# A change to a kernel

A Trainium2 kernel in Tile. Each change is traced through the code before it is run; then its result is given, and at the end why.

## The inputs

From the reference program:

~~~python
D_MODEL = 2048
BATCH = 1
SEQ = 512
DEPTH = 1
CTX_LEN = 256
GRID_W = 64
D_MIX = D_MODEL
GLA_HEADS = 4
GLA_DK = 128
GLA_DV = 256
GLA_KW = GLA_HEADS * GLA_DK
GLA_VW = GLA_HEADS * GLA_DV
GATE_RANK = 16
GATE_NORM = 16.0
CHUNK = 64
CONV_W = D_MIX - GLA_VW
CONV_K = 3
FFN_HIDDEN = -(-8 * D_MODEL // (3 * 256)) * 256
IN_COLS = 2 * GLA_KW + 2 * GLA_VW + 2 * GATE_RANK + 3 * CONV_W
EPS = 1e-6
kernel_name = "hymba_style_gla_shortconv_flow_block"
_drawn_inputs = setup_inputs
def setup_inputs(seed: int = 0) -> dict:
    key = jax.random.key(seed)
    ks = jax.random.split(key, 24)
    nrm = lambda k, shape, s: jax.random.normal(k, shape, jnp.float32) * s
    D, L = D_MODEL, DEPTH
    return {
        "x": nrm(ks[0], (BATCH, SEQ, D), 1.0),
        "c": nrm(ks[1], (BATCH, D), 1.0),
        "ctx": nrm(ks[2], (BATCH, CTX_LEN, D), 1.0),
        "c_ctx": nrm(ks[3], (D,), 1.0),
        "w_mod": nrm(ks[4], (L, D, 6 * D), 0.5 * D ** -0.5),
        "b_mod": nrm(ks[5], (L, 6 * D), 0.01),
        "norm1_g": 1.0 + nrm(ks[6], (L, D), 0.05),
        "norm2_g": 1.0 + nrm(ks[7], (L, D), 0.05),
        "w_in": nrm(ks[8], (L, D, IN_COLS), D ** -0.5),
        "w_gate_f": nrm(ks[9], (L, GATE_RANK, GLA_KW), GATE_RANK ** -0.5),
        "b_gate_f": nrm(ks[10], (L, GLA_KW), 0.1),
        "w_gate_b": nrm(ks[11], (L, GATE_RANK, GLA_KW), GATE_RANK ** -0.5),
        "b_gate_b": nrm(ks[12], (L, GLA_KW), 0.1),
        "gla_norm_g": 1.0 + nrm(ks[13], (L, GLA_DV), 0.05),
        "conv_w": nrm(ks[14], (L, CONV_K, CONV_W), CONV_K ** -0.5),
        "w_out": nrm(ks[15], (L, D_MIX, D), D_MIX ** -0.5),
        "w_ffn_gate": nrm(ks[16], (L, D, FFN_HIDDEN), D ** -0.5),
        "w_ffn_up": nrm(ks[17], (L, D, FFN_HIDDEN), D ** -0.5),
        "w_ffn_down": nrm(ks[18], (L, FFN_HIDDEN, D), FFN_HIDDEN ** -0.5),
        "final_g": 1.0 + nrm(ks[19], (D,), 0.05),
    }
def setup_inputs(seed=0):
    import zlib
    import numpy as np
    out = dict(_drawn_inputs(seed))
    spreads = {}
    factors = {'ctx': 3.25,
     'c_ctx': 4.959,
     'b_mod': 3.826,
     'norm2_g': 3.762,
     'w_gate_f': 3.641,
     'b_gate_f': 8.0,
     'w_gate_b': 3.18,
     'b_gate_b': 8.0,
     'gla_norm_g': 7.403}
    for name, (base, spread) in spreads.items():
        noise = np.random.default_rng([zlib.crc32(name.encode()), seed]).standard_normal(out[name].shape)
        drawn = base * np.exp(spread * noise) if base else spread * noise
        out[name] = __import__('jax').numpy.asarray(drawn.astype(out[name].dtype))
    for name, factor in factors.items():
        out[name] = (out[name] * factor).astype(out[name].dtype)
    return out
~~~

## The kernel

This version passes the check below. Parts that the changes do not touch are left out, as marked.

~~~python
from contextlib import ExitStack
import concourse.bass as bass
import concourse.tile as tile
from concourse import mybir
from concourse._compat import with_exitstack
F32 = mybir.dt.float32
F32R = mybir.dt.float32r
U8 = mybir.dt.uint8
AF = mybir.ActivationFunctionType
ALU = mybir.AluOpType
P = 128
D = 2048
KD = D // P
SEQ = 512
CTX = 256
NX = SEQ // P
NCT = CTX // P
HEADS = 4
DK = 128
DV = 256
CHUNK = 64
GRID_W = 64
CONV_T = 8
FFN = 5632
HT = FFN // P
HALF = SEQ // 2
NB = 512
# ... lines 28 to 33 stand in the diff
C_G1, C_G2, C_BMOD, C_GLA, C_CONV = 0, 16, 32, 128, 130
NCOLS = 154
B_ID, B_ONE = range(2)
B_TRIF, B_TRIB, B_SUFF, B_SUFB, B_MF, B_MB, B_ONE16, B_SELX, B_SELC = range(9)
NID, NBLK = 2, 9
S_SEL, S_QUAD = 0, 2
NSM = 34
@with_exitstack
def tile_hybrid_block(
    ctx: ExitStack,
    tc: tile.TileContext,
    xT, cT, xr, ccol, crow, fgrow, cid, cst, sm, cols, gates,
    wsc, wsh, wm2, wk, wv, wl, wq, wg, wc, wo, wu, wd,
    out,
):
    nc = tc.nc
# ... lines 50 to 57 stand in the diff
        return xpool.tile([P, SEQ], dtype, tag="t", name="big")
    def bank(name="bank"):
        return pspool.tile([P, 512], F32, tag="g", name=name, bufs=5)
    def abank(name="abank"):
        return pspool.tile([P, 512], F32, tag="a", name=name, bufs=3)
    def banks6():
        return [abank("acc6") for _ in range(3)] + [bank("acc6") for _ in range(3)]
    def mm(o, l, r, start, stop):
        nc.tensor.matmul(o, l, r, start=start, stop=stop, skip_group_check=True)
    def mm3(o, l, r, start, stop):
        mm(o, l[1], r[0], start, False)
        mm(o, l[0], r[1], False, False)
        mm(o, l[0], r[0], False, stop)
    def sl(pair, *idx):
        return pair[0][idx], pair[1][idx]
    def split(hi, lo, src, eng=None):
        nc.scalar.copy(hi, src)
        (eng or nc.vector).tensor_tensor(lo, src, hi, op=ALU.subtract)
    def split_scaled(hi, lo, src, scale):
        nc.scalar.activation(hi, src, AF.Copy, scale=scale)
        nc.vector.scalar_tensor_tensor(lo, src, scale, hi.bitcast(F32), op0=ALU.mult, op1=ALU.subtract)
    def split_shifted(hi, lo, src, shift):
        nc.scalar.activation(hi, src, AF.Identity, bias=shift)
        nc.vector.scalar_tensor_tensor(lo, src, shift, hi.bitcast(F32), op0=ALU.add, op1=ALU.subtract)
    def load_raw(src):
        n = src.shape[-1]
        r = wpool.tile([P, 1024], F32, tag="raw", name="raw", bufs=4)
        nc.sync.dma_start(r[:, :n], src)
        return r[:, :n]
    def load_w(src, k, eng=None):
        r = load_raw(src)
        n = r.shape[-1]
        hi = wpool.tile([P, 1024], F32R, tag="whi", name="whi", bufs=3)
        lo = wpool.tile([P, 1024], F32R, tag="wlo", name="wlo", bufs=3)
        split(hi[:, :n], lo[:, :n], r, eng)
        return (hi[:, :n].rearrange("p (k n) -> p k n", k=k),
                lo[:, :n].rearrange("p (k n) -> p k n", k=k))
# ... lines 95 to 98 left out
    def rsqrt_of_sum(pool, s, scale, n):
        ms = pool.tile([P, n], F32, tag="rs_m", name="rs_m", bufs=2)
        t = pool.tile([P, n], F32, tag="rs_t", name="rs_t", bufs=2)
        r = pool.tile([P, n], F32, tag="rs_r", name="rs_r", bufs=2)
        nc.vector.tensor_scalar(ms, s, scale, EPS, op0=ALU.mult, op1=ALU.add)
        nc.scalar.activation(t, ms, AF.Sqrt)
        nc.vector.reciprocal(r, t)
        nc.vector.tensor_tensor(t, r, r, op=ALU.mult)
        nc.vector.tensor_tensor(t, t, ms, op=ALU.mult)
        nc.vector.tensor_scalar(t, t, -0.5, 1.5, op0=ALU.mult, op1=ALU.add)
        nc.vector.tensor_tensor(r, r, t, op=ALU.mult)
        return r
    def row_bcast(ps, pool, r):
        for tt in range(r.shape[-1]):
# ... lines 113 to 126 left out
    ident, ones, one16 = cidt[:, B_ID, :], cidt[:, B_ONE, :], cstt[:, B_ONE16, :]
    onecol = cidt[:, B_ONE, 0:1]
    selt = smt[:, S_SEL : S_SEL + 2]
    es_hc = ExitStack()
    hcpool = es_hc.enter_context(tc.tile_pool(name="hcpool", bufs=1, side="right"))
    ccolt = hcpool.tile([P, KD, 2], F32, name="ccolt")
    silsh = hcpool.tile([P, 2, KD, 32], F32, tag="lg", name="silsh")
    sil, shs = silsh[:, 0], silsh[:, 1]
    bsc1 = hcpool.tile([P, KD], F32, name="bsc1")
# ... lines 136 to 138 left out
    nc.scalar.activation(sil[:, 0, 2:4], sil[:, 0, 2:4], AF.Silu)
    nc.scalar.activation(sil[:, :, 0:2], ccolt, AF.Silu)
    def mod_cols(src, c0, n):
        pm = bank("pm")
        w = n * P
        nk = SEQ // w
        for k0 in range(0, KD, nk):
            r = big().rearrange("p (k n) -> p k n", n=w)
            nc.sync.dma_start(r, src[k0 : k0 + nk, :, c0 * P : c0 * P + w].rearrange("k p n -> p k n"))
            for kk in range(nk):
# ... lines 149 to 151 left out
        if src is wsc and c0 == 0:
            nc.sync.dma_start(smt, sm)
            nc.sync.dma_start(colt, cols)
            nc.vector.tensor_scalar(bsc1, colt[:, C_BMOD + KD : C_BMOD + 2 * KD], 1.0, None, op0=ALU.add)
            wk0.append(load_w(wk[0], 2))
        tm = hcpool.tile([P, 512], F32, tag="tm", name="tm", bufs=1)
        nc.scalar.copy(tm[:, :w], pm[:, :w])
        pc = bank("pc")
# ... lines 160 to 163 left out
    saccx, saccc = big(), big()[:, :CTX]
    sc_at, sc_n = {0: 1, 1: 1, 2: 2, 4: 2, 6: 2, 8: 2, 10: 2, 12: 2, 14: 2}, {}
    def scaled_chunk(i):
        if i in sc_at:
            pcs = mod_cols(wsc, i, sc_at[i])
            for c in range(sc_at[i]):
                gx = hcpool.tile([P, 2], F32, tag="gx", name="gx", bufs=4)
                nc.vector.tensor_scalar(gx, pcs[:, 2 * c : 2 * c + 2], bsc1[:, i + c : i + c + 1], col(C_G1 + i + c),
                                        op0=ALU.add, op1=ALU.mult)
                sc_n[i + c] = gx
        gx = sc_n[i]
        xt = big()
        nc.sync.dma_start(xt, xT[:, i, :])
        ct = big()[:, :CTX]
# ... lines 178 to 184 stand in the diff
            split_scaled(hi, lo, src, gx[:, q : q + 1])
            dst.append((hi, lo))
            if i == 0:
                nc.scalar.activation(acc, src, AF.Square)
            else:
                sq = hcpool.tile([P, n], F32, tag=f"sq{q}", name="sq", bufs=2)
                nc.scalar.activation(sq, src, AF.Square)
                nc.gpsimd.tensor_tensor(acc, acc, sq, op=ALU.add)
    accs = banks6()
    acck, accc = accs[:HEADS], accs[HEADS:]
    scaled_chunk(0)
    for i in range(KD):
        if i % 2 == 0:
            wkp = load_w(wk[i // 2], 2) if i else wk0[0]
        if i + 1 < KD:
            scaled_chunk(i + 1)
        for h in range(HEADS):
            mm3(acck[h], sl(wkp, ALL, i % 2, slice(h * P, h * P + P)), hx[i], i == 0, i == KD - 1)
        for tt in range(NCT):
            mm3(accc[tt], sl(hc[i], ALL, slice(tt * P, tt * P + P)), sl(wkp, ALL, i % 2), i == 0, i == KD - 1)
# ... lines 205 to 208 left out
        for tt in range(NX):
            nc.gpsimd.tensor_copy(maskt[:, d, tt * P : tt * P + P], cstt[:, B_MF + d, :])
    kT, kc = [], []
    for h in range(HEADS):
        kT.append(big())
        (nc.scalar.copy if h % 2 else nc.vector.tensor_copy)(kT[h], acck[h])
    for tt in range(NCT):
        kc.append(big())
        (nc.scalar.copy if tt % 2 else nc.vector.tensor_copy)(kc[tt], accc[tt])
    pss = bank("pss")
    for tt in range(NX):
        mm(pss[:, tt : tt + 1], tok(saccx, tt), onecol, tt == 0, True)
    for tt in range(NCT):
        mm(pss[:, NX + tt : NX + tt + 1], tok(saccc, tt), onecol, False, True)
    r6 = rsqrt_of_sum(hcpool, pss[:, : NX + NCT], 1.0 / D, NX + NCT)
    rbx, rbc = big(), big()[:, :CTX]
    for dst, r in ((rbx, r6[:, :NX]), (rbc, r6[:, NX:])):
        pr = bank("pr")
        row_bcast(pr, hcpool, r)
        nc.scalar.copy(dst, pr[:, : dst.shape[-1]])
    wlt = big()
    wl3 = wlt.rearrange("p (k n) -> p k n", n=32)
    vx = [[None, None] for _ in range(HEADS)]
    vc = [[None, None] for _ in range(NCT)]
# ... lines 233 to 245 left out
    def stat(i, tt):
        if tt < NX:
            return sl(hx[i], ALL, slice(tt * P, tt * P + P))
        return sl(hc[i], ALL, slice((tt - NX) * P, (tt - NX) * P + P))
# ... lines 250 to 252 left out
    def lf_finish(pl, a, n):
        t = hcpool.tile([P, SEQ], F32, tag="lfs", name="lfs", bufs=1)
        nc.scalar.copy(t[:, :n], pl[:, :n])
        ps = bank("ps")
        mm(ps[:32, :n], smt[:, S_QUAD : S_QUAD + 32], t[:, :n], True, True)
        nc.scalar.copy(lfT[:32, a : a + n], ps[:32, :n])
# ... lines 259 to 261 left out
    pl = bank("pl")
    for i in range(KD):
        if i % 2 == 0:
            wvp = load_w(wv[0, i // 2], 2)
        for tt in range(NX + NCT):
            mm3(accv[tt], stat(i, tt), sl(wvp, ALL, i % 2), i == 0, i == KD - 1)
        if i % 4 == 3:
            pcs = mod_cols(wsh, i - 3, 4)
            for c in range(4):
                nc.vector.tensor_scalar(shs[:, i - 3 + c, 0:2], pcs[:, 2 * c : 2 * c + 2], col(C_BMOD + i - 3 + c),
                                        None, op0=ALU.add)
# ... lines 273 to 276 left out
    for tt in range(NX):
        for hh in range(2):
            if tt % 2 == 0:
                vx[hh][tt // 2] = xpool.tile([P, 2, DV], F32, tag="t", name="vx")
            nc.scalar.activation(vx[hh][tt // 2][:, tt % 2, :], accv[tt][:, hh * DV : hh * DV + DV], AF.Copy,
                                 scale=r6[:, tt : tt + 1])
    for tt in range(NCT):
        vc[tt][0] = big()
        nc.vector.tensor_scalar(vc[tt][0], accv[NX + tt], r6[:, NX + tt : NX + tt + 1], None, op0=ALU.mult)
    for h in range(HEADS):
        nc.vector.tensor_tensor(kT[h], kT[h], rbx, op=ALU.mult)
    nc.sync.dma_start(cbc, crow.partition_broadcast(P))
    nc.scalar.activation(cbc, cbc, AF.Silu)
    nmod, owed = [0], [0.0]
    def mod_some(n, last):
        owed[0] += n
        while owed[0] >= 1 and nmod[0] < last:
            j = nmod[0]
            for hf in range(2):
                w = load_raw(wm2[j][:, hf * 1024 : hf * 1024 + 1024])
                nc.vector.tensor_tensor_reduce(
                    out=w, in0=w, in1=cbc[:, hf * 1024 : hf * 1024 + 1024], scale=1.0, scalar=0.0,
# ... lines 299 to 305 stand in the diff
    def shares(i):
        if i == 0:
            sh_t["pl"] = bank("pl")
        pl, j = sh_t["pl"], 32 * (i % 4)
        for part in range(2):
            mm(pl[j : j + 32, :CTX], wl3[:, i, :], hc[i][part].bitcast(F32), i < 4 and part == 0, i >= 12 and part == 1)
        if i % 8 == 0:
            sh_t["pb"] = bank("pb")
        pb = sh_t["pb"]
        w = load_raw((wk if i < 8 else wv[0])[i % 8]).rearrange("p (k n) -> p k n", k=2)
# ... lines 316 to 319 left out
        if i % 8 == 7:
            t = hcpool.tile([P, SEQ], F32, tag="lfs", name="bs", bufs=1)
            nc.scalar.copy(t, pb)
            pbc = bank("pbc")
            mm(pbc, cstt[:, B_SELC, :], t, True, True)
            if i < 8:
                for tt in range(NCT):
                    nc.vector.scalar_tensor_tensor(kc[tt], kc[tt], r6[:, NX + tt : NX + tt + 1], pbc,
                                                   op0=ALU.mult, op1=ALU.add)
                pbk = bank("pbk")
# ... lines 330 to 333 left out
                for h in range(HEADS):
                    nc.vector.tensor_scalar(kT[h], kT[h], bk[:, 2 * h : 2 * h + 1], None, op0=ALU.add)
            else:
                for tt in range(NCT):
                    nc.vector.tensor_tensor(vc[tt][0], vc[tt][0], pbc, op=ALU.add)
                pbx = bank("pbx")
                mm(pbx, cstt[:, B_SELX, :], t, True, True)
                for hh in range(2):
                    for t2 in range(2):
                        for u in range(2):
                            v = vx[hh][t2][:, u, :]
                            nc.vector.tensor_tensor(v, v, pbx[:, hh * DV : hh * DV + DV], op=ALU.add)
    sh_t = {}
    accv = banks6()
    for i in range(KD):
        if i % 2 == 0:
            wvp = load_w(wv[1, i // 2], 2)
        for tt in range(NX + NCT):
            mm3(accv[tt], stat(i, tt), sl(wvp, ALL, i % 2), i == 0, i == KD - 1)
        if i < 4:
            shift_chunk(KD - 4 + i)
        if i < 5:
            lf_part(pl, KD - 5 + i)
        elif i == 5:
            lf_finish(pl, 0, SEQ)
# ... lines 359 to 364 stand in the diff
                vx[2 + hh][tt // 2] = xpool.tile([P, 2, DV], F32, tag="t", name="vx")
            nc.scalar.copy(vx[2 + hh][tt // 2][:, tt % 2, :], accv[tt][:, hh * DV : hh * DV + DV])
    for tt in range(NCT):
        vc[tt][1] = big()
        nc.vector.tensor_copy(vc[tt][1], accv[NX + tt])
    lf_finish(sh_t["pl"], SEQ, CTX)
    def log_gates(pool, tag, pzs, las):
        t = pool.tile([P, 2, 512], F32, tag=tag, name="lg")
        for i in range(2):
            nc.scalar.activation(t[:, i, :], pzs[i], AF.Abs)
        nc.scalar.activation(t, t, AF.Exp, scale=-1.0)
        nc.scalar.activation(t, t, AF.Ln, bias=onecol)
        for i in range(2):
            nc.vector.scalar_tensor_tensor(las[i], pzs[i], 0.0, t[:, i, :], op0=ALU.min, op1=ALU.subtract)
    def proj_units(acc, wsrc, x, units=(0, 1), part=ALL):
        for n, u in enumerate(units):
            w = load_w(wsrc[u], 8)
            for k in range(8):
                mm3(acc[:, part], sl(w, ALL, k), sl(x[8 * u + k], ALL, part), n == 0 and k == 0, n == 1 and k == 7)
            yield
    S0 = []
    q_t = {}
    def do_q(h):
        acc = abank("acc")
        yield from proj_units(acc, wq[h], hx)
        q_t[h] = big()
        nc.scalar.activation(q_t[h], acc, AF.Copy, scale=QSCALE)
    def do_ctx():
        las, kds = [], [[], []]
        for d in range(2):
            pzs = [bank("pzs") for _ in range(NCT)]
            for tt in range(NCT):
                mm(pzs[tt], lfT[:, SEQ + tt * P : SEQ + tt * P + P], gatet[:, d, :], True, True)
            las.append([big() for _ in range(NCT)])
            log_gates(hcpool, "lg", pzs, las[d])
            yield
        for d in range(2):
            for tt in range(NCT):
                pz = bank("pz")
# ... lines 404 to 407 left out
                tag, bufs = (("sq0", 2), (("lfs", "tm")[tt], 1))[d]
                e = hcpool.tile([P, 512], F32, tag=tag, name="kdc", bufs=bufs)
                nc.scalar.activation(e, pz, AF.Exp)
                nc.vector.tensor_tensor(e, e, kc[tt], op=ALU.mult)
                kds[d].append(e)
            yield
        S0[:] = [xpool.tile([P, 2, DV], F32, tag="t", name="s0") for h in range(HEADS)]
# ... lines 415 to 426 left out
    def do_g(h):
        for vh in range(2):
            acc = abank("acc")
# ... lines 430 to 434 left out
        for _ in stages:
            next(fill, None)
            mod_some(MOD_STEP, 64)
        for _ in fill:
# ... lines 439 to 442 left out
    gp = es_g.enter_context(tc.tile_pool(name="gp", bufs=1, side="right"))
# ... lines 444 to 450 left out
        for tt in range(NX):
# ... lines 452 to 456 left out
    def do_gla(h):
        pk = bank("pk")
        for tt in range(NX):
# ... lines 460 to 502 left out
        for step in range(NX):
# ... lines 504 to 518 left out
            for d in range(2):
                mm(opart(tts[d]), tok(qe[d], tts[d]), smid[d], step == 0, False)
            yield
        for tt in range(NX):
            mm(opart(tt), tok(sc, tt), vpart(tt), False, tt % 2 == 1)
        on = gp.tile([P, NX, DV], F32, tag="on", name="on")
        ss = gp.tile([P, NX], F32, tag="ss", name="ss")
        for tt in range(NX):
            nc.scalar.activation(on[:, tt, :], opart(tt), AF.Square, accum_out=ss[:, tt : tt + 1])
        r = rsqrt_of_sum(gp, ss, 1.0 / DV, NX)
        for tt in range(NX):
            nc.scalar.activation(on[:, tt, :], opart(tt), AF.Copy, scale=r[:, tt : tt + 1])
        yield
        for vh in range(2):
            pt = bank("pt")
            for tt in range(NX):
                nc.tensor.transpose(tok(pt, tt), on[:, tt, vh * P : vh * P + P], ident)
            m = mix[2 * h + vh]
            nc.vector.scalar_tensor_tensor(m, pt, col(C_GLA + vh), m, op0=ALU.mult, op1=ALU.mult)
    def do_conv(c):
        acc = abank("acc")
        yield from proj_units(acc, wc[2, c], hx)
        xs = big()
        nc.scalar.copy(xs, acc)
        acc = abank("acc")
        yield from proj_units(acc, wc[1, c], hx)
        nc.vector.tensor_tensor(xs, xs, acc, op=ALU.mult)
        y = big()
        w = [col(C_CONV + j * CONV_T + c) for j in range(3)]
        nc.vector.tensor_scalar(y, xs, w[1], None, op0=ALU.mult)
        y3 = y.rearrange("p (r t) -> p r t", t=GRID_W)
        u3 = xs.rearrange("p (r t) -> p r t", t=GRID_W)
        nc.vector.scalar_tensor_tensor(y3[:, :, 1:], u3[:, :, :-1], w[0], y3[:, :, 1:], op0=ALU.mult, op1=ALU.add)
        nc.vector.scalar_tensor_tensor(y3[:, :, :-1], u3[:, :, 1:], w[2], y3[:, :, :-1], op0=ALU.mult, op1=ALU.add)
        acc = abank("acc")
        yield from proj_units(acc, wc[0, c], hx)
        nc.vector.tensor_tensor(y, y, acc, op=ALU.mult)
        mix[8 + c] = y
    weave(do_gates(), (None for g in (do_g(0), do_conv(0)) for _ in g))
    for h in range(HEADS):
        fill = [do_conv(c) for c in (2 * h, 2 * h + 1) if c]
        if h + 1 < HEADS:
            fill.insert(0, do_g(h + 1))
        if h + 2 < HEADS:
            fill.insert(0, do_q(h + 2))
        weave(do_gla(h), (None for g in fill for _ in g))
    mod_some(64, 64)
    mod_finish(0, 64)
    nc.vector.tensor_scalar(gsc2, modv[:, 32:48], 1.0, None, op0=ALU.add)
# ... lines 568 to 669 stand in the diff
        def added(name, tt0, c):
            def f(acc):
                for t in range(2):
                    nc.vector.tensor_tensor(s[name][t], s[name][t], acc[t], op=ALU.add)
                    take(tt0 + t, c, s[name][t], None)
            return f
        def direct(acc):
            for t in range(2):
                take(2 + t, 0, None, acc[t])
# ... lines 679 to 744 stand in the diff
                if kk:
                    nc.vector.tensor_scalar(dst[:, kk, :], src, gsc2[:, k : k + 1], modv[:, 16 + k : 17 + k],
                                            op0=ALU.mult, op1=ALU.add)
                else:
# ... lines 749 to 793 stand in the diff
        A = new_a(nk)
        pieces = []
        for u in range(nk // 2):
            ld = []
            for hf in range(2):
                for kh in range(2):
                    t = xpool.tile([P, 2, HALF], F32, tag="t", name="ar")
                    k = h0 + kh * nk + 2 * u
# ... lines 802 to 824 stand in the diff
                o = y[tt][d]
                x = big()
                nc.sync.dma_start(x, xnd[tt, :, d * NB : d * NB + NB])
                nc.vector.tensor_tensor(o, o, gt2b[d], op=ALU.mult)
# ... lines 829 to 847 stand in the diff
    i = np.arange(P)
    a, b = i[:, None], i[None, :]
    w = np.float32(1.0 / GATE_NORM)
    h = P // 2
    cid = np.zeros((P, NID, P), np.float32)
    cid[:, B_ID] = a == b
    cid[:, B_ONE] = 1.0
    blk = np.zeros((P, NBLK, P), np.float32)
# ... lines 856 to 871 left out
def _layout(np, inputs):
# ... lines 873 to 878 left out
    def blocks(w, k1, k2, cols):
        c1, w2, c2 = cols
        cut = lambda m, k, c: m.reshape(-1, P, m.shape[1])[k][:, :, c * NB : c * NB + NB]
        return np.stack([cut(m, k, c).reshape(-1, 2, P, NB).transpose(0, 2, 1, 3).reshape(-1, P, 2 * NB)
                         for k in (k1, k2) for m, c in ((w, c1), (w2, c2))])
    def colmaj(v):
        return v.reshape(-1, P).T
    x, cx, c, cc = f("x")[0], f("ctx")[0], f("c")[0], f("c_ctx")
    w_in, w_mod = f("w_in")[0], f("w_mod")[0]
    cid, blk, sm = _constants(np)
    cols = np.concatenate(
        [colmaj(f("norm1_g")[0]), colmaj(f("norm2_g")[0]), colmaj(f("b_mod")[0]),
         colmaj(f("gla_norm_g")[0])] + [colmaj(f("conv_w")[0][j]) for j in range(3)], axis=1)
    gates = np.zeros((33, 2, 512), np.float32)
    gates[0:16, 0] = f("w_gate_f")[0]
    gates[16:32, 1] = f("w_gate_b")[0]
    gates[32, 0] = f("b_gate_f")[0]
# ... lines 896 to 902 stand in the diff
        r1, r2 = list(range(h0, h0 + n)), list(range(h0 + n, h0 + 2 * n))
        wd += [blocks(wfd, r1, r2, (2 * p, wfd, 2 * p + 1)).reshape(-1, P, 2 * NB) for p in range(NBD // 2)]
        h0 += 2 * n
    wd = np.concatenate(wd)
    return {
        "xT": x.T.reshape(KD, P, SEQ).transpose(1, 0, 2),
        "cT": cx.T.reshape(KD, P, CTX).transpose(1, 0, 2),
        "xr": x.reshape(NX, P, D),
        "ccol": np.stack([colmaj(c), colmaj(cc)], axis=2),
        "crow": c,
        "fgrow": f("final_g")[None],
        "cid": cid, "cst": blk, "sm": sm, "cols": cols, "gates": gates,
        "wsc": w_mod[:, 2048:4096].reshape(KD, P, D),
        "wsh": w_mod[:, 0:2048].reshape(KD, P, D),
        "wm2": w_mod[:, 4096:].T.reshape(64, P, D),
        "wk": kpairs(w_in[:, 512:1024]),
        "wv": np.stack([kpairs(w_in[:, 1024:1536]), kpairs(w_in[:, 1536:2048])]),
        "wl": w_in[:, 3072:3104].reshape(KD, P, 32).transpose(1, 0, 2),
# ... lines 921 to 923 left out
        "wo": np.stack([blocks(wo, k1, k2, (2 * p, wo, 2 * p + 1)) for p in range(NBD // 2)]),
        "wu": np.stack([blocks(wfg, halves[0], halves[1], (j, wfu, j)) for j in range(NPU)]),
        "wd": wd,
    }
def kernel(**inputs):
    import numpy as np
    import concourse.bacc as bacc
    from concourse.bass_utils import run_bass_kernel_spmd
    nc = bacc.Bacc("TRN2", target_bir_lowering=False, num_devices=1, dynamic_dma_scratch_size=1024)
    arrays, args = {}, []
    for name, a in _layout(np, inputs).items():
# ... lines 935 to 941 stand in the diff
~~~

## The check

Each version is built for the chip and then run in the instruction-level simulator with its race detector on. The run must end, and the outputs must be finite and agree with the reference within bounds. A version can fail by a data race, a semaphore race, a deadlock, NaN or inf, wrong values, a read of memory that it has not written, or a refusal by the build. The simulator fills memory that was never written with NaN and refuses most reads of bytes that still belong to an earlier tile. Tile gives a tile its slot at its first write; tiles of one tag take their slots in the order in which the code first writes them, while other ready work may be reordered; a deadlock over slots is found when the kernel is built.

## Change 1, to the kernel above

~~~diff
--- before.py
+++ after.py
@@ -28,6 +28,7 @@
 NBD = D // NB
 NPU = FFN // NB
 GROUPS = (6, 6, 6, 4)
+MIX1, MIX2 = (8, 9, 10, 11, 0, 1, 2, 3), (12, 13, 4, 5, 14, 15, 6, 7)
 EPS = 1e-6
 GATE_NORM = 16.0
 QSCALE = DK ** -0.5
@@ -50,8 +51,9 @@
     ALL = slice(None)
     cpool = ctx.enter_context(tc.tile_pool(name="cpool", bufs=1))
     wpool = ctx.enter_context(tc.tile_pool(name="wpool", bufs=1))
-    xpool = ctx.enter_context(tc.tile_pool(name="xpool", bufs=72))
-    pspool = ctx.enter_context(tc.tile_pool(name="pspool", bufs=1, space=bass.MemoryType.PSUM))
+    xpool = ctx.enter_context(tc.tile_pool(name="xpool", bufs=56))
+    es_ps = ExitStack()
+    pspool = es_ps.enter_context(tc.tile_pool(name="pspool", bufs=1, space=bass.MemoryType.PSUM))
     es_ep = ExitStack()
     epool = es_ep.enter_context(tc.tile_pool(name="epool", bufs=1, side="right"))
     def big(dtype=F32):
@@ -178,7 +180,11 @@
         nc.sync.dma_start(ct, cT[:, i, :])
         for n, src, acc, dst, q in ((SEQ, xt, saccx, hx, 0), (CTX, ct, saccc, hc, 1)):
             if q == 0:
-                hi, lo = (xpool.tile([P, n], F32R, tag="t", name=name) for name in ("hhi", "hlo"))
+                if i % 2:
+                    both = wpool.tile([P, 2, n], F32R, tag="ch", name="hhl", bufs=8)
+                    hi, lo = both[:, 0, :], both[:, 1, :]
+                else:
+                    hi, lo = (xpool.tile([P, n], F32R, tag="t", name=name) for name in ("hhi", "hlo"))
             else:
                 both = xpool.tile([P, 2, n], F32R, tag="t", name="chl")
                 hi, lo = both[:, 0, :], both[:, 1, :]
@@ -299,7 +305,7 @@
                     op0=ALU.mult, op1=ALU.add, accum_out=modacc[:, j, hf : hf + 1])
             nmod[0] += 1
             owed[0] -= 1
-    MOD_STEP = 0.95
+    MOD_STEP = 0.7
     def mod_finish(a, b):
         nc.vector.tensor_tensor(modv[:, a:b], modacc[:, a:b, 0], modacc[:, a:b, 1], op=ALU.add)
         nc.vector.tensor_tensor(modv[:, a:b], modv[:, a:b], colt[:, C_BMOD + 32 + a : C_BMOD + 32 + b], op=ALU.add)
@@ -359,6 +365,7 @@
         else:
             for k in ((2 * i - 12, 2 * i - 11) if i < 12 else (i,)):
                 shares(k)
+        mod_some(1, 16)
     for tt in range(NX):
         for hh in range(2):
             if tt % 2 == 0:
@@ -568,102 +575,115 @@
     nc.vector.tensor_tensor(gsc2, gsc2, colt[:, C_G2 : C_G2 + KD], op=ALU.mult)
     es_g.close()
     es_ep.close()
-    fpool = ctx.enter_context(tc.tile_pool(name="fpool", bufs=1, side="right"))
+    fpool = ctx.enter_context(tc.tile_pool(name="fpool", bufs=1, side="right", reuse_waits="tile"))
+    es_ps.close()
+    ps2 = ctx.enter_context(tc.tile_pool(name="ps2", bufs=8, space=bass.MemoryType.PSUM, reuse_waits="tile"))
     A11, S1, S2, S4, S3, A12, A22 = range(7)
-    def f2k(name):
-        return fpool.tile([P, NB], F32, tag="e", name=name, bufs=8)
+    def bank8(name="bank8"):
+        return ps2.tile([P, 512], F32, tag="b", name=name)
+    def row2k(name):
+        return fpool.tile([P, NB], F32, tag="e", name=name, bufs=17)
     def new_a(nk):
         return [[None] * (nk // 2) for _ in range(7)]
-    def a_unit(A, i, u):
+    def a_unit(A, i, u, spill=()):
         if A[i][u] is None:
-            A[i][u] = tuple(xpool.tile([P, 2, HALF], F32R, tag="t", name=f"a{i}{p}") for p in "hl")
+            A[i][u] = tuple(fpool.tile([P, 2, HALF], F32R, tag="e", name=f"a{i}{p}", bufs=17) if (i, u) in spill else
+                            xpool.tile([P, 2, HALF], F32R, tag="t", name=f"a{i}{p}") for p in "hl")
         return A[i][u]
-    def prep_a(A, pieces):
+    def prep_a(A, pieces, order=(A11, S1, S2, S4, S3, A12, A22), eng=None, spill=()):
         tmp = {}
-        def put(n, i, src):
-            hi, lo = a_unit(A, i, pieces[n][0])
-            split(hi[:, pieces[n][1], :], lo[:, pieces[n][1], :], src)
+        tt = (eng or nc.vector).tensor_tensor
+        def put(u, sel, i, src):
+            hi, lo = a_unit(A, i, u, spill)
+            split(hi[:, sel, :], lo[:, sel, :], src)
+        def one(i, u, sel, a11, a12, a21, a22):
+            if i == S1:
+                if u not in tmp:
+                    tmp[u] = xpool.tile([P, 2, HALF], F32, tag="t", name="s")
+                tt(tmp[u][:, sel, :], a21(), a22(), op=ALU.add)
+            elif i == S2:
+                tt(tmp[u][:, sel, :], tmp[u][:, sel, :], a11(), op=ALU.subtract)
+            elif i == S4:
+                tt(tmp[u][:, sel, :], a12(), tmp[u][:, sel, :], op=ALU.subtract)
+            if i == S3:
+                t = xpool.tile([P, 2, HALF], F32, tag="t", name="s3")[:, sel, :]
+                tt(t, a11(), a21(), op=ALU.subtract)
+                put(u, sel, i, t)
+            elif i in (S1, S2, S4):
+                put(u, sel, i, tmp[u][:, sel, :])
+            else:
+                put(u, sel, i, {A11: a11, A12: a12, A22: a22}[i]())
+        for group in order:
+            for piece in pieces:
+                for i in group if type(group) is tuple else (group,):
+                    one(i, *piece)
+            yield
+    ALL_STEPS = ("1", "5", "63", "7", "24")
+    def seven(A, wsrc, nk, after, steps=ALL_STEPS, before={}):
+        nu = nk // 2
         tt = nc.vector.tensor_tensor
-        for n, (u, sel, a11, a12, a21, a22) in enumerate(pieces):
-            put(n, A11, a11())
-        yield
-        for n, (u, sel, a11, a12, a21, a22) in enumerate(pieces):
-            if u not in tmp:
-                tmp[u] = xpool.tile([P, 2, HALF], F32, tag="t", name="s")
-            tt(tmp[u][:, sel, :], a21(), a22(), op=ALU.add)
-            put(n, S1, tmp[u][:, sel, :])
-        yield
-        for n, (u, sel, a11, a12, a21, a22) in enumerate(pieces):
-            t = tmp[u][:, sel, :]
-            tt(t, t, a11(), op=ALU.subtract)
-            put(n, S2, t)
-        yield
-        for n, (u, sel, a11, a12, a21, a22) in enumerate(pieces):
-            t = tmp[u][:, sel, :]
-            tt(t, a12(), t, op=ALU.subtract)
-            put(n, S4, t)
-        yield
-        for n, (u, sel, a11, a12, a21, a22) in enumerate(pieces):
-            t = xpool.tile([P, 2, HALF], F32, tag="t", name="s3")[:, sel, :]
-            tt(t, a11(), a21(), op=ALU.subtract)
-            put(n, S3, t)
-        yield
-        for n, (u, sel, a11, a12, a21, a22) in enumerate(pieces):
-            put(n, A12, a12())
-        yield
-        for n, (u, sel, a11, a12, a21, a22) in enumerate(pieces):
-            put(n, A22, a22())
-        yield
-    def seven(A, wsrc, nk, after, between=lambda n: None):
-        nu = nk // 2
-        chain = [None] * nu
-        tt = nc.vector.tensor_tensor
-        def raw(b, u):
-            return load_raw(wsrc(b, u))
-        def b11(u):
-            r = fpool.tile([P, 2 * NB], F32, tag="ch", name="ch", bufs=4)
-            nc.sync.dma_start(r, wsrc(0, u))
-            chain[u] = r
+        X, Y, Z, a, b = [], [], [], [None] * nu, [None] * nu
+        def held(bl, u):
+            r = wpool.tile([P, 2 * NB], F32, tag="ch", name="ch", bufs=8)
+            nc.sync.dma_start(r, wsrc(bl, u))
             return r
-        def t1(u):
-            tt(chain[u], raw(1, u), chain[u], op=ALU.subtract)
-            return chain[u]
-        def t2(u):
-            tt(chain[u], raw(3, u), chain[u], op=ALU.subtract)
-            return chain[u]
-        def t3(u):
-            r, r2 = raw(3, u), raw(1, u)
-            tt(r, r, r2, op=ALU.subtract)
-            return r
-        def t4(u):
-            tt(chain[u], raw(2, u), chain[u], op=ALU.subtract)
-            return chain[u]
-        X, Y, Z = [], [], []
-        plan = (
-            ("u1", A11, b11, X, abank, True), ("v", S1, t1, Y, bank, True), ("u2", S2, t2, X, None, False),
-            ("c12", S4, lambda u: raw(3, u), Y, None, False), ("u3", S3, t3, X, None, False),
-            ("c11", A12, lambda u: raw(2, u), Z, bank, True), ("c21", A22, t4, X, None, False),
-        )
-        for n, (name, i, src, acc, alloc, first) in enumerate(plan):
-            if first:
-                acc += [alloc("acc"), alloc("acc")]
+        def product(i, u, r, acc, first):
+            hi = wpool.tile([P, 1024], F32R, tag="whi", name="whi", bufs=3)
+            lo = wpool.tile([P, 1024], F32R, tag="wlo", name="wlo", bufs=3)
+            split(hi, lo, r)
+            if first and u == 0:
+                acc += [bank8("acc"), bank8("acc")]
+            for t in range(2):
+                for k in range(2):
+                    mm3(acc[t], sl(A[i][u], ALL, k, slice(t * P, t * P + P)),
+                        (hi[:, k * NB : k * NB + NB], lo[:, k * NB : k * NB + NB]),
+                        first and u == 0 and k == 0, u == nu - 1 and k == 1)
+        for step in steps:
+            if step in before:
+                before[step]()
             for u in range(nu):
-                r = src(u)
-                hi = wpool.tile([P, 1024], F32R, tag="whi", name="whi", bufs=3)
-                lo = wpool.tile([P, 1024], F32R, tag="wlo", name="wlo", bufs=3)
-                split(hi, lo, r)
-                for t in range(2):
-                    for k in range(2):
-                        mm3(acc[t], sl(A[i][u], ALL, k, slice(t * P, t * P + P)),
-                            (hi[:, k * NB : k * NB + NB], lo[:, k * NB : k * NB + NB]),
-                            first and u == 0 and k == 0, u == nu - 1 and k == 1)
-            after[name](acc)
-            between(n)
-    def sums(take):
+                end = u == nu - 1
+                if step == "1":
+                    a[u] = held(0, u)
+                    product(A11, u, a[u], X, True)
+                    if end:
+                        after["u1"](X)
+                elif step == "5":
+                    b[u] = held(1, u)
+                    tt(a[u], b[u], a[u], op=ALU.subtract)
+                    product(S1, u, a[u], Y, True)
+                    if end:
+                        after["v"](Y)
+                elif step == "63":
+                    d = load_raw(wsrc(3, u))
+                    tt(a[u], d, a[u], op=ALU.subtract)
+                    product(S2, u, a[u], X, False)
+                    if end:
+                        after["u2"](X)
+                    product(S4, u, d, Y, False)
+                    tt(b[u], d, b[u], op=ALU.subtract)
+                    if end:
+                        after["c12"](Y)
+                elif step == "7":
+                    product(S3, u, b[u], X, False)
+                    if end:
+                        after["u3"](X)
+                else:
+                    c = load_raw(wsrc(2, u))
+                    if "2" in step:
+                        product(A12, u, c, Z, True)
+                        if end:
+                            after["c11"](Z)
+                    if "4" in step:
+                        tt(a[u], c, a[u], op=ALU.subtract)
+                        product(A22, u, a[u], X, False)
+                        if end:
+                            after["c21"](X)
+    def sums(take, roomy=False):
         s = {}
         def copied(name):
             def f(acc):
-                s[name] = [f2k(name) for _ in range(2)]
+                s[name] = [big() if roomy and name == "v" else row2k(name) for _ in range(2)]
                 for t in range(2):
                     nc.scalar.copy(s[name][t], acc[t])
             return f
@@ -679,66 +699,49 @@
         return {"u1": copied("u1"), "v": copied("v"), "u2": copied("u2"), "c12": added("u2", 0, 1),
                 "u3": added("v", 2, 1), "c11": added("u1", 0, 0), "c21": direct}
     def cols_to_row(a, name):
-        pt = bank("ptr")
+        pt = bank8("ptr")
         nc.tensor.transpose(pt[:KD, :P], modv[:, a : a + KD], ident)
-        t = fpool.tile([KD, P], F32, name=name)
+        t = row2k(name)[:KD, :P]
         nc.scalar.copy(t, pt[:KD, :P])
         row = tc.dram_tile([1, D], F32, name=name + "d")
-        nc.sync.dma_start(row.rearrange("a (k p) -> (a k) p", p=P), t)
+        nc.scalar.dma_start(row.rearrange("a (k p) -> (a k) p", p=P), t)
         return row
-    def bcast(row, d):
-        t = big()
-        nc.sync.dma_start(t, row[0, d * NB : d * NB + NB].partition_broadcast(P))
-        return t
+    def bcast(row, d, tile):
+        nc.sync.dma_start(tile, row[0, d * NB : d * NB + NB].partition_broadcast(P))
+        return tile
     gt1d, gt2d = cols_to_row(0, "gt1"), cols_to_row(48, "gt2")
     A = new_a(16 // 2)
     mx = lambda i, hf: (lambda: mix[i][:, hf * HALF : hf * HALF + HALF])
-    for _ in prep_a(A, [(k // 2, k % 2, mx(8 + k, 0), mx(k, 0), mx(8 + k, 1), mx(k, 1)) for k in range(8)]):
+    for _ in prep_a(A, [(n // 2, n % 2, mx(k, 0), mx(l, 0), mx(k, 1), mx(l, 1)) for n, (k, l) in enumerate(zip(MIX1, MIX2))],
+                    (A11, S1, S2, S4, S3, (A12, A22)), spill=((A22, 2), (A22, 3))):
         pass
     xn = [[None] * NBD for _ in range(NX)]
     ssq = fpool.tile([P, NX, NBD], F32, name="ssq")
-    for p in range(NBD // 2):
-        gb = [bcast(gt1d, 2 * p + c) for c in range(2)]
-        for tt in range(NX):
-            for c in range(2):
-                xn[tt][2 * p + c] = big()
-                nc.sync.dma_start(xn[tt][2 * p + c], xr[tt, :, (2 * p + c) * NB : (2 * p + c) * NB + NB])
-        def take(tt, c, t, acc):
-            d = 2 * p + c
-            if t is None:
-                t = f2k("g21")
-                nc.vector.tensor_tensor(t, acc, gb[c], op=ALU.mult)
-            else:
-                nc.vector.tensor_tensor(t, t, gb[c], op=ALU.mult)
-            nc.vector.tensor_tensor(xn[tt][d], xn[tt][d], t, op=ALU.add)
-            nc.scalar.activation(t, xn[tt][d], AF.Square, accum_out=ssq[:, tt, d : d + 1])
-        seven(A, lambda b, u: wo[p, b, u], 8, sums(take))
     xnd = tc.dram_tile([NX, P, D], F32, name="xnd")
-    def row_scale(tt0, n):
+    def row_scale(ss, tt0, n):
         s = fpool.tile([P, n], F32, tag="ss", name="ss", bufs=2)
-        nc.vector.tensor_reduce(s, ssq[:, tt0 : tt0 + n, :], axis=mybir.AxisListType.X, op=ALU.add)
+        nc.vector.tensor_reduce(s, ss[:, tt0 : tt0 + n, :], axis=mybir.AxisListType.X, op=ALU.add)
         return rsqrt_of_sum(fpool, s, 1.0 / D, n)
-    raws = {}
-    def norm2(hf):
-        r = row_scale(2 * hf, 2)
-        xs = [[None] * NBD for _ in range(2)]
-        for d in (0, 1, 2, 3):
+    raws, xs = {}, {}
+    def norm2_scale(hf):
+        r = row_scale(ssq, 2 * hf, 2)
+        for d in range(NBD):
             for t in range(2):
-                src = xn[2 * hf + t][d]
-                nc.sync.dma_start(xnd[2 * hf + t, :, d * NB : d * NB + NB], src)
-                xs[t][d] = big()
-                if t:
-                    nc.vector.tensor_scalar(xs[t][d], src, r[:, t : t + 1], None, op0=ALU.mult)
+                xs[2 * hf + t, d] = big()
+                if (d + t) % 2:
+                    nc.vector.tensor_scalar(xs[2 * hf + t, d], xn[2 * hf + t][d], r[:, t : t + 1], None, op0=ALU.mult)
                 else:
-                    nc.scalar.activation(xs[t][d], src, AF.Copy, scale=r[:, t : t + 1])
+                    nc.scalar.activation(xs[2 * hf + t, d], xn[2 * hf + t][d], AF.Copy, scale=r[:, t : t + 1])
+    def norm2_back(hf):
         for u in range(8):
-            pt = bank("pt")
-            dst = xpool.tile([P, 2, HALF], F32, tag="t", name="h2")
+            pt = bank8("pt")
+            dst = row2k("h2") if hf else xpool.tile([P, SEQ], F32, tag="t", name="h2")
+            dst = dst.rearrange("p (k t) -> p k t", k=2)
             for kk in range(2):
                 k = 2 * u + kk
                 for t in range(2):
                     nc.tensor.transpose(pt[:, (2 * kk + t) * P : (2 * kk + t) * P + P],
-                                        xs[t][k // 4][:, k % 4 * P : k % 4 * P + P], ident)
+                                        xs[2 * hf + t, k // 4][:, k % 4 * P : k % 4 * P + P], ident)
             for kk in range(2):
                 k = 2 * u + kk
                 src = pt[:, kk * HALF : kk * HALF + HALF]
@@ -749,45 +752,75 @@
                     nc.scalar.activation(dst[:, kk, :], src, AF.Identity, scale=gsc2[:, k : k + 1],
                                          bias=modv[:, 16 + k : 17 + k])
             raws[hf, u] = dst
-    A = new_a(8)
-    norm2(0)
+    A2 = new_a(8)
     rw = lambda hf, u: (lambda: raws[hf, u])
-    gen = prep_a(A, [(u, ALL, rw(0, u), rw(0, 4 + u), rw(1, u), rw(1, 4 + u)) for u in range(4)])
-    next(gen)
+    gen = prep_a(A2, [(u, ALL, rw(0, u), rw(0, 4 + u), rw(1, u), rw(1, 4 + u)) for u in range(4)],
+                 (A11, A12, S1, S2, S4, S3, A22))
+    def half_a():
+        norm2_scale(0)
+        norm2_back(0)
+        next(gen)
+        next(gen)
+    for p in range(NBD // 2):
+        gb = [None, None]
+        def load_x(p=p, gb=gb):
+            for c in range(2):
+                gb[c] = bcast(gt1d, 2 * p + c, big())
+                for tt in range(NX):
+                    xn[tt][2 * p + c] = row2k("xn") if p == 0 else big()
+                    nc.sync.dma_start(xn[tt][2 * p + c], xr[tt, :, (2 * p + c) * NB : (2 * p + c) * NB + NB])
+        def take(tt, c, t, acc):
+            d = 2 * p + c
+            if t is None:
+                t = row2k("g21")
+                nc.vector.tensor_tensor(t, acc, gb[c], op=ALU.mult)
+            else:
+                nc.vector.tensor_tensor(t, t, gb[c], op=ALU.mult)
+            nc.vector.tensor_tensor(xn[tt][d], xn[tt][d], t, op=ALU.add)
+            nc.scalar.activation(t, xn[tt][d], AF.Square, accum_out=ssq[:, tt, d : d + 1])
+            nc.scalar.dma_start(xnd[tt, :, d * NB : d * NB + NB], xn[tt][d])
+        before = {"63": load_x}
+        if p:
+            before["7"] = half_a
+        seven(A, lambda b, u: wo[p, b, u], 8, sums(take, True), ("1", "5", "63", "2", "7", "4") if p else ALL_STEPS, before)
+    norm2_scale(1)
+    A = A2
     actd = tc.dram_tile([HT, P, SEQ], F32, name="actd")
     acts = {}
+    def half_b():
+        norm2_back(1)
+        for _ in gen:
+            pass
     def back(j, q):
-        pt = bank("pt")
+        pt = bank8("pt")
         for tt in range(NX):
             nc.tensor.transpose(tok(pt, tt), acts[j][tt][:, q * P : q * P + P], ident)
-        t = big()
+        t = row2k("at")
         nc.scalar.copy(t, pt)
-        nc.sync.dma_start(actd[4 * j + q], t)
+        nc.scalar.dma_start(actd[4 * j + q], t)
     for j in range(NPU):
         got = acts[j] = [None] * NX
         ups = {}
         def take(tt, c, t, acc):
             if c == 1:
                 ups[tt] = t
-                return
-            if t is None:
-                t = f2k("g21")
-                nc.scalar.activation(t, acc, AF.Silu)
+            elif t is None:
+                got[tt] = row2k("g21")
+                nc.scalar.activation(got[tt], acc, AF.Silu)
             else:
+                got[tt] = t
                 nc.scalar.activation(t, t, AF.Silu)
-            nc.vector.tensor_tensor(t, t, ups[tt], op=ALU.mult)
-            got[tt] = t
-        def between(n):
-            if j == 0 and n == 0:
-                norm2(1)
-                for _ in gen:
-                    pass
-            if j and n < 4:
-                back(j - 1, n)
-        seven(A, lambda b, u: wu[j, b, u], 8, sums(take), between)
+            if tt in ups and got[tt] is not None:
+                nc.vector.tensor_tensor(got[tt], got[tt], ups[tt], op=ALU.mult)
+        if j == 0:
+            steps, before = ("1", "2", "5", "63", "7", "4"), {"5": half_b}
+        else:
+            steps = ALL_STEPS
+            before = {s: (lambda q=q: back(j - 1, q)) for q, s in enumerate(("5", "63", "7", "24"))}
+        seven(A, lambda b, u: wu[j, b, u], 8, sums(take), steps, before)
     for q in range(4):
         back(NPU - 1, q)
-    y = [[big() for _ in range(NBD)] for _ in range(NX)]
+    y = [[row2k("y") for _ in range(NBD)] for _ in range(NX)]
     ssf = fpool.tile([P, NX, NBD], F32, name="ssf")
     h0 = w0 = 0
     for g, nk in enumerate(GROUPS):
@@ -802,23 +835,28 @@
                     nc.sync.dma_start(t, actd[k : k + 2, :, hf * HALF : hf * HALF + HALF].rearrange("k p t -> p k t"))
                     ld.append(lambda t=t: t)
             pieces.append((u, ALL, *ld))
-        for _ in prep_a(A, pieces):
+        for _ in prep_a(A, pieces, eng=nc.gpsimd):
             pass
         last = g == len(GROUPS) - 1
         if last:
-            gt2b = [bcast(gt2d, d) for d in range(NBD)]
+            gt2b = [bcast(gt2d, d, big()) for d in range(NBD)]
         for p in range(NBD // 2):
+            fast = last and p == 1
             def upd(tt0, c, new):
                 def f(acc):
                     for t in range(2):
                         o = y[tt0 + t][2 * p + c]
                         if g == 0 and new:
                             nc.scalar.copy(o, acc[t])
+                        elif fast:
+                            nc.vector.tensor_tensor(o, o, acc[t], op=ALU.add)
                         else:
-                            nc.vector.tensor_tensor(o, o, acc[t], op=ALU.add)
+                            s = big()
+                            nc.scalar.copy(s, acc[t])
+                            nc.gpsimd.tensor_tensor(o, o, s, op=ALU.add)
                         if last and not new:
                             finish_block(tt0 + t, 2 * p + c)
-                    if last and p == 1 and c == 0 and not new:
+                    if fast and c == 0 and not new:
                         finish_rows(tt0)
                 return f
             def finish_block(tt, d):
@@ -829,19 +867,18 @@
                 nc.vector.tensor_tensor(o, o, x, op=ALU.add)
                 nc.scalar.activation(x, o, AF.Square, accum_out=ssf[:, tt, d : d + 1])
             def finish_rows(tt0):
-                s = fpool.tile([P, 2], F32, tag="ss", name="ss", bufs=2)
-                nc.vector.tensor_reduce(s, ssf[:, tt0 : tt0 + 2, :], axis=mybir.AxisListType.X, op=ALU.add)
-                r = rsqrt_of_sum(fpool, s, 1.0 / D, 2)
+                r = row_scale(ssf, tt0, 2)
                 for t in range(2):
                     for d in range(NBD):
                         o = y[tt0 + t][d]
                         nc.vector.scalar_tensor_tensor(o, o, r[:, t : t + 1], fgb[d], op0=ALU.mult, op1=ALU.mult)
                         nc.sync.dma_start(out[tt0 + t, :, d * NB : d * NB + NB], o)
-            if last and p == 1:
-                fgb = [bcast(fgrow, d) for d in range(NBD)]
+            if fast:
+                fgb = [bcast(fgrow, d, big()) for d in range(NBD)]
             seven(A, lambda b, u: wd[w0 + b * (nk // 2) + u], nk, {
                 "u1": upd(0, 0, True), "v": upd(2, 1, True), "u2": upd(0, 1, True), "c12": upd(0, 1, False),
-                "u3": upd(2, 1, False), "c11": upd(0, 0, False), "c21": upd(2, 0, g == 0)})
+                "u3": upd(2, 1, False), "c11": upd(0, 0, False), "c21": upd(2, 0, g == 0)},
+                ("1", "5", "63", "2", "7", "4") if fast else ALL_STEPS)
             w0 += 2 * nk
         h0 += 2 * nk
 def _constants(np):
@@ -896,7 +933,7 @@
     gates[32, 1] = f("b_gate_b")[0]
     conv = w_in[:, 3104:]
     wo, wfg, wfu, wfd = f("w_out")[0], f("w_ffn_gate")[0], f("w_ffn_up")[0], f("w_ffn_down")[0]
-    k1, k2 = list(range(8, 16)), list(range(8))
+    k1, k2 = list(MIX1), list(MIX2)
     halves = list(range(8)), list(range(8, 16))
     wd, h0 = [], 0
     for n in GROUPS:
@@ -935,7 +972,7 @@
         arrays[name] = np.ascontiguousarray(a)
         args.append(nc.dram_tensor(name, a.shape, mybir.dt.from_np(a.dtype), kind="ExternalInput").ap())
     args.append(nc.dram_tensor("out", (NX, P, D), F32, kind="ExternalOutput").ap())
-    with tile.TileContext(nc) as tc:
+    with tile.TileContext(nc) as tc, tc.manual_schedule(engines={mybir.EngineType.SP}):
         tile_hybrid_block(tc, *args)
     r = run_bass_kernel_spmd(nc, [arrays], core_ids=[0])
     return np.ascontiguousarray(r.results[0]["out"]).reshape(1, SEQ, D)
~~~

### Trace

1. Hunks in order.
- `MIX1`/`MIX2` permutations are added.
- `xpool` goes 72 to 56 slots; `pspool` moves into `es_ps`.
- Odd `hx` chunks move to `wpool` tag `ch` (8 slots of 4 KiB).
- `MOD_STEP` becomes 0.7, and `mod_some(1, 16)` joins the second V loop.
- The tail gets `fpool` tag `e` with 17 slots, and `ps2` with 8 banks.
- `prep_a`, `seven` and `sums` are rewritten.
- `norm2` is split in two and, except for `norm2_scale(1)`, moved into the step hooks; `xnd`/`actd`/row stores go to the scalar queue.
- The FFN `take` is reordered; `y` moves to `e`; down-projection sums go to GpSimd.
- The last pass has a new step order; `_layout` uses MIX1/MIX2; SP gets `manual_schedule`.

2. Space. Before: xpool 144 KiB, wpool 16+12+12 = 40 KiB, sum 184. After: 112 + (40+32) = 184. Tail fpool before: `e` 16 KiB, `ch` 16 KiB, gt1/gt2 rows 1 KiB, so 33. After: 34. Growth is 1 KiB. The `cpool` lines are left out, so no total can be formed. PSUM: 5+3 = 8 banks closed by `es_ps.close()`, then 8 in `ps2`. No later printed line calls `bank` or `abank`.

3. Early slots. Did h fit before only because of 72? It held 16×2 (hx) + 16 (hc) = 48, leaving 24. Now xpool holds 8×2 + 16 = 32 of 56, leaving 24 again. The eight odd chunks fill exactly eight `ch` slots. `both[:, 0, :]` is [P, 512], so `sl(hx[i], ALL, ...)` still indexes properly. `held` wants `ch` only after the last `proj_units(..., hx)` in `do_conv(7)`.

4. `mod_some(1, 16)`: `owed` gains 1 per trip, so i=0 takes j=0 and i=15 takes j=15. `cbc` is loaded and passed through Silu above the loop. Later `mod_some(64, 64)` brings `nmod` to 64 before `mod_finish(0, 64)`. Only `raw` slots are touched, each freed by its reduce.

5. Permutation. Piece n pairs (8,12),(9,13),(10,4),(11,5),(0,14),(1,15),(2,6),(3,7); all sixteen appear once. `k1, k2 = list(MIX1), list(MIX2)` lays out `wo` rows in that same order, in pairs, matching `n // 2, n % 2`.

6. First `prep_a`, xpool live count, starting at 16 mix. A11: 24. S1: +4 tmp +8 = 36. S2: 44. S4: at most 52, then tmp leaves: 48. S3 unit 0: 48+1+2 = 51; `mix[k]` for MIX1 dies piece by piece because A11, S1 and S2 already read it, so each unit nets zero. After S3: 48. (A12, A22): unit 0 reaches 52, then 50; unit 1 reaches 54, then 52; units 2 and 3 spill A22, reaching 54, ending at 52. `e` holds 4 spilled tiles.

7. wo, p=0. "1": u1 brings `e` to 6. "5": `v` uses `big()` (`roomy`), xpool 54. "63": `load_x` adds two gb, xpool 56 exactly, and eight xn in `e`, 14; u2 makes 16; c12 consumes u2, 14. "7": u3 frees v. "24": c11 frees u1, 12; `direct` takes g21 tiles, at most 14. The end is xpool 52, `e` 12. No request exceeds 56 or 17.

8. p=1. A11 dies after "1" (44); v then S1 leaving gives 38; `load_x` adds ten, 48. u2 makes `e` 16. S2 and S4 die, 32 left; "2" frees A12, 24. Does `half_a` read `ssq` too early? Rows tt 0,1 need d=3 from c12 (in "63") and d=2 from c11 (in "2"); both precede "7". xs: 32; the xpool xn of tt 0,1 leave: 28; h2: 36, then 28; A2's A11 and A12: 44. After "7" and "4": 28. `norm2_scale(1)` sits after c21, so rows 2,3 are complete.

9. `seven` algebra. a = B11; b = B12, a = B12−B11; a = B22−a; b = B22−B12; a = B21−a. These equal the old t1, t2, t3, t4. X gets A11, S2, S3, A22; Y gets S1, S4; Z gets A12. `after["u2"](X)` is written before the S3 product, and `added("v", ...)` takes X after it. In the order "2","7","4", block 21 is loaded twice and `a` is untouched between. `ch`: four a plus four b = 8. `raw` holds one tile per u. Banks: X2+Y2+Z2 plus one `pt` stays within 8.

10. FFN j=0. "1" and "2" read only A11 and A12, produced by the two `next(gen)` calls under order `(A11, A12, S1, ...)`. `half_b` runs before "5". h2 in `e`: 2+8 = 10. xpool: 32, xs out gives 24; S1 plus tmp 36; S2 44; S4 starts at 44 and each unit adds 2 while tmp and `raws[0,4+u]` leave, ending at 44. S3 ends at 48; A22 reads `raws[1,4+u]` from `e`, ending at 56. Does anything ask xpool during the later j trips? `copied` uses `row2k`, as do g21 and `back`; nothing does.

11. `take`: j=0 sets got[0,1] at c11 without ups, multiplies at c12; rows 2,3 multiply at c21. For j=1..10, c12 and u3 set ups while got is None, and the product comes at c11/c21. Once per row each way. `e` for j≥1: acts 4, u1, v, u2 six, at one: 11.

12. Down projection. `y` takes 16 of 17 `e` slots, first written in g=0 by u1, v, u2 and the new c21; `back(10, q)` precedes them in code. Later requests use `big()`. xpool for nk=6: 12 loads, S4 peak about 39, A at 42, two or so `s`. Last group 28 plus gt2b, fgb and x. GpSimd has no PSUM path by the PSUM page of the Trainium skill; `nc.scalar.copy(s, acc[t])` moves the bank out first, so `nc.gpsimd.tensor_tensor(o, o, s, ...)` sees only SBUF. `prep_a(..., eng=nc.gpsimd)` reads `ar` tiles and tmp, both SBUF.

13. Last pass: `finish_rows(0)` fires at c11, after c12 finished d=3 of rows 0,1. `finish_rows(2)` fires at c21, after u3. p=0 supplied d=0,1.

14. SP in code order: can a load wait on something later? Every slot request above finds enough tiles whose accessors all come earlier in code. Stores that wait on compute (xnd, actd, rows) sit on the scalar queue; out stores follow their producers. The DMA page of the Trainium skill says separate queues do not order a read after a write, so the xnd and actd reloads need a completion wait; both are declared `tc.dram_tile` and accessed through it, where dependencies are recorded. `reuse_waits` and `manual_schedule` internals are not printed.

15. Forecast. No fault was found. The riskiest access is the A22 fill in `half_b`, reaching 56 of 56 xpool slots; `dst = row2k("h2") if hf else ...` keeps it at that figure. A remaining doubt is the unseen pool options. The version is expected to pass.

Verdict before the run: it passes the check (chance of passing: 85 in 100).

### Result

The version passed the check. It also gave the right result on a Trainium2 chip.

## Why change 1 passed

A near version deadlocked:

~~~text
DeadlockException: Deadlock detected!
Tile a6h_6050 (needed by I-6052, InstTensorCopy from kernel.py::76) is waiting for a slot of tag 't' of pool 'xpool' (bufs=56); all of that tag's slots are held by a0h_5862, a0h_5868, a0h_5874, a0h_5880, a0l_5863, a0l_5869, a0l_5875, a0l_5881, a1h_5888, a1h_5897, a1h_5906, a1h_5915, a1l_5889, a1l_5898, a1l_5907, a1l_5916, a2h_5923, a2h_5931, a2h_5939, a2h_5947, a2l_5924, a2l_5932, a2l_5940, a2l_5948, a3h_5955, a3h_5963, a3h_5971, a3h_5979, a3l_5956, a3l_5964, a3l_5972, a3l_5980, a4h_5988, a4h_5998, a4h_6008, a4h_6018, a4l_5989, a4l_5999, a4l_6009, a4l_6019, a5h_6026, a5h_6032, a5h_6038, a5h_60 [cut]
[cut]
~~~

From that version to this one (the hunks that bear on the fault; one other is left out):

~~~diff
--- before.py
+++ after.py
@@ -586,32 +586,36 @@
     def new_a(nk):
         return [[None] * (nk // 2) for _ in range(7)]
-    def a_unit(A, i, u):
+    def a_unit(A, i, u, spill=()):
         if A[i][u] is None:
-            A[i][u] = tuple(xpool.tile([P, 2, HALF], F32R, tag="t", name=f"a{i}{p}") for p in "hl")
+            A[i][u] = tuple(fpool.tile([P, 2, HALF], F32R, tag="e", name=f"a{i}{p}", bufs=17) if (i, u) in spill else
+                            xpool.tile([P, 2, HALF], F32R, tag="t", name=f"a{i}{p}") for p in "hl")
         return A[i][u]
-    def prep_a(A, pieces, order=(A11, S1, S2, S4, S3, A12, A22), eng=None):
+    def prep_a(A, pieces, order=(A11, S1, S2, S4, S3, A12, A22), eng=None, spill=()):
         tmp = {}
         tt = (eng or nc.vector).tensor_tensor
         def put(u, sel, i, src):
-            hi, lo = a_unit(A, i, u)
+            hi, lo = a_unit(A, i, u, spill)
             split(hi[:, sel, :], lo[:, sel, :], src)
-        for i in order:
-            for u, sel, a11, a12, a21, a22 in pieces:
-                if i == S1:
-                    if u not in tmp:
-                        tmp[u] = xpool.tile([P, 2, HALF], F32, tag="t", name="s")
-                    tt(tmp[u][:, sel, :], a21(), a22(), op=ALU.add)
-                elif i == S2:
-                    tt(tmp[u][:, sel, :], tmp[u][:, sel, :], a11(), op=ALU.subtract)
-                elif i == S4:
-                    tt(tmp[u][:, sel, :], a12(), tmp[u][:, sel, :], op=ALU.subtract)
-                if i == S3:
-                    t = xpool.tile([P, 2, HALF], F32, tag="t", name="s3")[:, sel, :]
-                    tt(t, a11(), a21(), op=ALU.subtract)
-                    put(u, sel, i, t)
-                elif i in (S1, S2, S4):
-                    put(u, sel, i, tmp[u][:, sel, :])
-                else:
-                    put(u, sel, i, {A11: a11, A12: a12, A22: a22}[i]())
+        def one(i, u, sel, a11, a12, a21, a22):
+            if i == S1:
+                if u not in tmp:
+                    tmp[u] = xpool.tile([P, 2, HALF], F32, tag="t", name="s")
+                tt(tmp[u][:, sel, :], a21(), a22(), op=ALU.add)
+            elif i == S2:
+                tt(tmp[u][:, sel, :], tmp[u][:, sel, :], a11(), op=ALU.subtract)
+            elif i == S4:
+                tt(tmp[u][:, sel, :], a12(), tmp[u][:, sel, :], op=ALU.subtract)
+            if i == S3:
+                t = xpool.tile([P, 2, HALF], F32, tag="t", name="s3")[:, sel, :]
+                tt(t, a11(), a21(), op=ALU.subtract)
+                put(u, sel, i, t)
+            elif i in (S1, S2, S4):
+                put(u, sel, i, tmp[u][:, sel, :])
+            else:
+                put(u, sel, i, {A11: a11, A12: a12, A22: a22}[i]())
+        for group in order:
+            for piece in pieces:
+                for i in group if type(group) is tuple else (group,):
+                    one(i, *piece)
             yield
     ALL_STEPS = ("1", "5", "63", "7", "24")
@@ -676,9 +680,9 @@
                         if end:
                             after["c21"](X)
-    def sums(take):
+    def sums(take, roomy=False):
         s = {}
         def copied(name):
             def f(acc):
-                s[name] = [row2k(name) for _ in range(2)]
+                s[name] = [big() if roomy and name == "v" else row2k(name) for _ in range(2)]
                 for t in range(2):
                     nc.scalar.copy(s[name][t], acc[t])
@@ -709,5 +713,6 @@
     A = new_a(16 // 2)
     mx = lambda i, hf: (lambda: mix[i][:, hf * HALF : hf * HALF + HALF])
-    for _ in prep_a(A, [(n // 2, n % 2, mx(k, 0), mx(l, 0), mx(k, 1), mx(l, 1)) for n, (k, l) in enumerate(zip(MIX1, MIX2))]):
+    for _ in prep_a(A, [(n // 2, n % 2, mx(k, 0), mx(l, 0), mx(k, 1), mx(l, 1)) for n, (k, l) in enumerate(zip(MIX1, MIX2))],
+                    (A11, S1, S2, S4, S3, (A12, A22)), spill=((A22, 2), (A22, 3))):
         pass
     xn = [[None] * NBD for _ in range(NX)]
@@ -761,5 +766,5 @@
         def load_x(p=p, gb=gb):
             for c in range(2):
-                gb[c] = bcast(gt1d, 2 * p + c, row2k("gb"))
+                gb[c] = bcast(gt1d, 2 * p + c, big())
                 for tt in range(NX):
                     xn[tt][2 * p + c] = row2k("xn") if p == 0 else big()
@@ -778,5 +783,5 @@
         if p:
             before["7"] = half_a
-        seven(A, lambda b, u: wo[p, b, u], 8, sums(take), ("1", "5", "63", "2", "7", "4") if p else ALL_STEPS, before)
+        seven(A, lambda b, u: wo[p, b, u], 8, sums(take, True), ("1", "5", "63", "2", "7", "4") if p else ALL_STEPS, before)
     norm2_scale(1)
     A = A2
~~~

The near version broke in the first `prep_a`, which starts over 16 live `mix` tiles in a 56-slot `xpool`. After S3, 40 tiles of A and the eight MIX2 `mix` tiles fill 48 slots. The near version then made all of A12, +8 = 56, before any A22. Each MIX2 tile is read again by A22, so none could leave. The message agrees: `a6h_6050` waits for tag 't' at bufs=56, and the legible holders run from a0 to a5, before the cut.

The passing version groups `(A12, A22)`, so both splits of a piece are written before the next piece and its `mix` tile is released. Unit 0 peaks at 52 and leaves 50; unit 1 peaks at 54 and leaves 52. Grouping alone would need 58 at unit 3 (not run), so `spill=((A22, 2), (A22, 3))` puts four tiles in tag `e`; units 2 and 3 peak at 54 and leave 52.

The four tiles must then fit among 17 `e` slots. With `v` and `gb` still there the first pass would need 4+2+2+2+8+2 = 20 (not run). `big() if roomy and name == "v"` and `bcast(gt1d, 2 * p + c, big())` bring `e` to 16 and `xpool` to exactly 56.

The slot rule comes from the build's message; the counts come from the code.

The trace in hindsight. The forecast was right. Step 6 decided it: its 50, 52, 54 and 52 recount correctly, and step 7 closes the knock-on sums at 56 and 16. Step 15 put the greatest risk at the `half_b` A22 fill, which also reaches 56. The near run shows the first `prep_a` was where the near version broke, and the trace did not say that grouping and spill are what hold it. Step 12's "S4 peak about 39" is false: in code order, with each `tmp` leaving after its unit, it is 37. Steps 2 and 14 rested partly on left-out `cpool` lines and on unprinted `manual_schedule` and `reuse_waits` behaviour; the pass settles that this kernel fits and builds with them. The stated chip run gave the right result.

To carry over. When a change shrinks a tile pool, count live slots tile by tile through each fill loop, checking whether the source tiles can be released before the next request, and recount any other tag that receives the spilled tiles.
